# A change to a kernel

A Trainium2 kernel in Tile for eight cores. Each change is traced through the code before it is run; then its result is given, and at the end why.

## The inputs

From the reference program:

~~~python
D_MODEL = 1024
BATCH = 1
SEQ = 1024
DEPTH = 2
N_AB_LAYERS = (DEPTH + 1) // 2
N_C_LAYERS = DEPTH // 2
RG_WIDTH = D_MODEL
RG_BLOCKS = 8
RG_BLOCK_DIM = RG_WIDTH // RG_BLOCKS
RG_CONV = 4
RG_C = 8.0
HG_WIDTH = D_MODEL
HG_HEAD_DIM = 128
HG_HEADS = HG_WIDTH // HG_HEAD_DIM
HG_CHUNK = 64
AB_IN_WIDTH = 2 * RG_WIDTH + 4 * HG_WIDTH
AB_MIX_WIDTH = RG_WIDTH + HG_WIDTH
AB_SPLITS = [RG_WIDTH, 2 * RG_WIDTH, 2 * RG_WIDTH + HG_WIDTH,
             2 * RG_WIDTH + 2 * HG_WIDTH, 2 * RG_WIDTH + 3 * HG_WIDTH]
RW_WIDTH = 2 * D_MODEL
RW_HEAD_DIM = 64
RW_HEADS = RW_WIDTH // RW_HEAD_DIM
RW_LORA = 64
RMS_EPS = 1e-6
GN_EPS = 64e-5
kernel_name = "hybrid_rglru_hgrn2_rwkv7_trunk"
_first_inputs = setup_float32
_narrow_inputs = setup_float32
~~~

The reference program's inputs, by name, type and shape, before any split over the cores:

~~~text
x: bfloat16 [1, 1024, 1024]
ab_norm_g: bfloat16 [1, 1024]
ab_w_in: bfloat16 [1, 1024, 6144]
rg_conv_w: bfloat16 [1, 4, 1024]
rg_conv_b: bfloat16 [1, 1024]
rg_w_a: bfloat16 [1, 8, 128, 128]
rg_b_a: bfloat16 [1, 1024]
rg_w_x: bfloat16 [1, 8, 128, 128]
rg_b_x: bfloat16 [1, 1024]
rg_lambda: bfloat16 [1, 1024]
hg_lb_logits: bfloat16 [2, 1024]
hg_norm_g: bfloat16 [1, 128]
ab_w_out: bfloat16 [1, 2048, 1024]
c_norm_g: bfloat16 [1, 1024]
c_mu: bfloat16 [1, 6, 1024]
c_w_r: bfloat16 [1, 1024, 2048]
c_w_k: bfloat16 [1, 1024, 2048]
c_w_v: bfloat16 [1, 1024, 2048]
c_w_g: bfloat16 [1, 1024, 2048]
c_w0: bfloat16 [1, 2048]
c_w1: bfloat16 [1, 1024, 64]
c_w2: bfloat16 [1, 64, 2048]
c_a0: bfloat16 [1, 2048]
c_a1: bfloat16 [1, 1024, 64]
c_a2: bfloat16 [1, 64, 2048]
c_k_k: bfloat16 [1, 2048]
c_k_a: bfloat16 [1, 2048]
c_r_k: bfloat16 [1, 32, 64]
c_lnx_g: bfloat16 [1, 2048]
c_lnx_b: bfloat16 [1, 2048]
c_w_o: bfloat16 [1, 2048, 1024]
final_g: bfloat16 [1024]
~~~

## The kernel

This version passes the check below. Parts that the changes do not touch are left out, as marked.

~~~python
import math
from contextlib import ExitStack
from concourse import bass, mybir
from concourse import masks as cmasks
from concourse.libnrt import (
    TRN2_NUM_CORES_PER_NODE,
    PhysicalAddress,
    get_dma_mask_from_physical,
    logical_to_physical_core_id,
)
BF = mybir.dt.bfloat16
F32 = mybir.dt.float32
AF = mybir.ActivationFunctionType
OP = mybir.AluOpType
G8 = [list(range(8))]
AX = ("core_a", "core_b", "hbm")
W = 130
NEG = -math.exp(-0.5)
SLOTS = [1, 2, 4, 3, 5, 6, 7]
def input_shard_spec():
    return {
        "rg_conv_w": (None, None, AX),
# ... lines 23 to 43 left out
PA = [
# ... lines 45 to 52 left out
PB = [
# ... lines 54 to 68 left out
            phys = [logical_to_physical_core_id(first + r, arm.node_id_4, trn_type="TRN2") for r in range(8)]
            masks = [get_dma_mask_from_physical(ph, phys[0]) for ph in phys]
            pa = PhysicalAddress.from_phys(phys[0], node_id=arm.node_id_4)
            if rank == 0:
                cc.wait_entry_barrier(synchronizes=[dst[:]])
                for r in SLOTS:
                    cc.wait_inc(cc.sems[r - 1], bin(masks[r]).count("1"), acquire=[dst[:, r]])
            else:
                cc.remote_dma(
                    dst[:, rank, :],
                    src[:],
                    remote_sem=cc.sems[rank - 1],
                    pid=pa.pnc,
                    routing_id=pa.rid,
                    dma_engine_mask=masks[rank],
                )
def flat_rows(ap, n):
    nd = len(ap.shape)
    f = ap[tuple(slice(None) for _ in range(nd))].flatten()
    return f.rearrange("(r f) -> r f", r=n)
def kernel(tc, ins, outs):
    nc = tc.nc
    V, S, P, T = nc.vector, nc.scalar, nc.gpsimd, nc.tensor
    pid = nc.partition_id()
    E = mybir.EngineType
    CORE3 = {E.Activation, E.DVE, E.PE, E.Pool}
    def mm(out, lhsT, rhs, start=True, stop=True):
        T.matmul(out, lhsT, rhs, start=start, stop=stop, skip_group_check=True)
    def act(out, in_, func, bias=None, scale=1.0, accum_out=None):
        kw = {}
        if bias is not None:
            kw["bias"] = bias
        if accum_out is not None:
            kw["accum_out"] = accum_out
        S.activation(out, in_, func, scale=scale, **kw)
    def ln_exp():
        S.preload_act_table_set("natural_log_exp_and_others")
    def exp_tanh():
        S.preload_act_table_set("exp_and_others")
    def warm(ps, src, n):
        for _ in range(n):
            mm(ps, ident[:], src)
    def flat(x):
        return x.rearrange("p a b -> p (a b)")
    def blk(x):
        return x.rearrange("p (c t) -> p c t", c=8)
    def blk4(x):
        return x.rearrange("p (c t) -> p c t", c=4)
    def a2a(out, in_, pattern, after=None):
        with tc.collective(replica_groups=G8, shared_outs=[out], sems=1) as cc:
            (recv,) = cc.sems
            inc = cc.remote_dma_broadcast_einops(out, in_, remote_sem=recv, **pattern)
            if after is not None:
                after()
            cc.wait_inc(recv, inc, acquire=[out])
    AG = dict(repeat="R p a f -> S p a R f")
    H = [slice(0, 512), slice(512, 1024)]
    HB = [slice(0, 4), slice(4, 8)]
    st_all = ExitStack()
    with st_all:
        cp = st_all.enter_context(tc.sbuf_pool(name="const", bufs=1))
        rp = st_all.enter_context(tc.sbuf_pool(name="rlong", bufs=1, side="right"))
        wg_ = st_all.enter_context(tc.sbuf_pool(name="wg", bufs=1))
        hstk, wstk, ostk = ExitStack(), ExitStack(), ExitStack()
        hp = hstk.enter_context(tc.sbuf_pool(name="hp", bufs=1, side="right"))
        wp = wstk.enter_context(tc.sbuf_pool(name="wts", bufs=1))
        wop = ostk.enter_context(tc.sbuf_pool(name="wop", bufs=1))
        ident = cp.tile([128, 128], BF, name="ident")
        prowA = cp.tile([128, 128], BF, name="prowA")
        prowB = cp.tile([128, 128], BF, name="prowB")
        eps = cp.tile([128, 6], F32, name="eps")
        wrk = [wp.tile([128, 8, 256], BF, name=f"wrk{i}") for i in range(3)]
        wrk.append(wg_.tile([128, 8, 256], BF, name="wrk3"))
        lora1 = wp.tile([128, 8, 128], BF, name="lora1")
        lora2 = wp.tile([128, 256], BF, name="lora2")
        wab = wp.tile([128, 2, 128], BF, name="wab")
        wout = wop.tile([128, 16, 1024], BF, name="wout")
        xown = hp.tile([128, 1024], BF, name="xown")
        xh = hp.tile([8, 1024], BF, name="xh")
        esel = hp.tile([8, W], BF, name="esel")
        ish = hp.tile([128, W], BF, name="ish")
        yg = hp.tile([128, 2, 8, W], BF, name="yg")
        DM = hp.tile([128, 32, 128], BF, name="DM")
        DI = {2: 0, 1: 8, 4: 16, 0: 24}
        hT = rp.tile([128, 8, W], BF, name="hT")
        lT = rp.tile([128, 8, 128], BF, name="lT")
        xig = rp.tile([128, 8, 128], BF, name="xig")
        GG = [rp.tile([128, 8], F32, name=f"GG{p}") for p in range(2)]
        hc = rp.tile([128, 16], F32, name="hc")
        m2 = cp.tile([128, 256], BF, name="m2")
        mL = cp.tile([128, 128], BF, name="mL")
        ones = cp.tile([128, 128], BF, name="ones")
        obd = cp.tile([128, 128], BF, name="obd")
        obdh = cp.tile([128, 128], BF, name="obdh")
        cbd = cp.tile([128, 128], BF, name="cbd")
        bdm = cp.tile([128, 2, 128], BF, name="bdm")
        idp = cp.tile([128, 64], BF, name="idp")
        esrc = cp.tile([8, 9], BF, name="esrc")
        PC = {}
        npar = [0, 0]
        for s_, lst in enumerate((PA, PB)):
            for name, n in lst:
                PC[name] = (s_, npar[s_])
                npar[s_] += n
        pcols = [cp.tile([128, npar[s_]], F32, name=f"pcol{s_}") for s_ in range(2)]
        def col(name, i=0, n=1):
            s_, o = PC[name]
            return pcols[s_][:, o + i : o + i + n]
        def diag(out, cols, n):
            P.affine_select(
                out=out,
                in_=cols.unsqueeze(2).broadcast_to([128, n, 128]),
                compare_op=OP.is_equal,
                fill=0.0,
                base=0,
                pattern=[[0, n], [-1, 128]],
                channel_multiplier=1,
            )
        lwstk, hpstk = ExitStack(), ExitStack()
        hph = hpstk.enter_context(tc.psum_pool(name="hph", bufs=1))
        with lwstk:
            lw = lwstk.enter_context(tc.sbuf_pool(name="l1w", bufs=1))
            win = [lw.tile([128, 8, 128], BF, name=f"win{j}") for j in range(6)]
            xnT = lw.tile([128, 8, 8, 128], BF, name="xnT")
            def ldw(j):
                nc.sync.dma_start(
                    out=win[j][:],
                    in_=ins["ab_w_in"][0, :, bass.ds(pid * 128 + j * 1024, 128)].rearrange("(k p) f -> p k f", p=128),
                )
            with (
                tc.sbuf_pool(name="xp", bufs=1) as xp,
                tc.psum_pool(name="xpt", bufs=2) as xps,
                tc.manual_schedule(engines={E.Activation, E.DVE, E.PE, E.Pool, E.SP}),
            ):
                gbc = xp.tile([128, 1024], BF, name="gbc")
                xn = xp.tile([128, 1024], BF, name="xn")
                xo = xp.tile([128, 8, 128], BF, name="xo")
                nc.sync.dma_start(out=xown[:], in_=ins["x"][0, bass.ds(pid * 128, 128), :])
                nc.sync.dma_start(out=gbc[:], in_=ins["ab_norm_g"][0:1, :].broadcast_to([128, 1024]))
                cmasks.make_identity(nc, ident[:])
                P.memset(esrc[:], 0.0)
                P.tensor_copy(esrc[:, 1:9], ident[0:8, 0:8])
                P.memset(esel[:], 0.0)
                P.memset(prowA[:], 0.0)
                for i, v in enumerate((1e-6, 64e-5, 1.0, 1e-18, -math.log(2.0), 0.0)):
                    P.memset(eps[:, i : i + 1], v)
                ln_exp()
# ... lines 216 to 230 left out
                ss = xp.tile([128, 1], F32, name="ss")
                rs = xp.tile([128, 1], F32, name="rs")
                junk = xp.tile([128, 1024], BF, name="junk")
# ... lines 234 to 236 left out
                tps = [xps.tile([128, 4, 128], BF, name="xps") for _ in range(2)]
# ... lines 238 to 243 left out
                wps = xps.tile([128, 512], F32, name="wps")
# ... lines 245 to 247 left out
                def later():
                    P.memset(win[1][0:1, 0, 0:1], 0.0)
# ... lines 250 to 255 left out
                for k in range(4):
# ... lines 257 to 259 left out
                    )
                nc.sync.dma_start(out=lora1[:, :, 0:64], in_=ins["c_w1"][0].rearrange("(k p) f -> p k f", p=128))
                nc.sync.dma_start(out=lora1[:, :, 64:128], in_=ins["c_a1"][0].rearrange("(k p) f -> p k f", p=128))
                nc.sync.dma_start(out=lora2[0:64, :], in_=ins["c_w2"][0])
                nc.sync.dma_start(out=lora2[64:128, :], in_=ins["c_a2"][0])
# ... lines 265 to 277 left out
            hps = [hph.tile([128, 3, W], F32, name=f"hps{i}") for i in range(3)]
            def hview(d):
                return hps[d // 3][:, d % 3, :]
            def hmix(c):
                for d in range(8):
                    for R_ in range(8):
                        mm(hview(d), wout[:, c * 8 + R_, d * 128 : d * 128 + 128], yg[:, c, R_, :], start=False, stop=(R_ == 7 and c == 1))
# ... lines 285 to 288 left out
            ):
                def pt(shape=None, dt=F32):
                    return pp.tile(shape or [128, 512], dt, name="pp")
# ... lines 292 to 294 left out
                dg = lp.tile([128, 4, 128], BF, name="dg")
                diag(dg[:], col("rg_conv_w", 0, 4), 4)
                sc = lp.tile([128, 16], F32, name="sc")
# ... lines 298 to 300 left out
                act(sc[:, 1:2], sc[:, 1:2], AF.Ln, bias=eps[:, 2:3])
                V.tensor_scalar(sc[:, 2:3], lam, -1.0, 0.0, OP.mult, OP.max)
                V.tensor_tensor(sc[:, 6:7], col("hg_lb_logits", 0), col("hg_lb_logits", 1), OP.subtract)
                exp_tanh()
# ... lines 305 to 314 left out
                def proj(j, n):
                    ps = pt()
                    for k in range(8):
                        mm(ps[:], win[j][:, k, :], flat(xnT[:, k])[:, H[n]], start=(k == 0), stop=(k == 7))
                    return ps
# ... lines 320 to 323 left out
                thf = lp.tile([128, 1024], F32, name="thf")
# ... lines 325 to 327 left out
                lf = lp.tile([128, 1024], F32, name="lf")
                ln_exp()
                act(lf[:], thf[:], AF.Ln, scale=sc[:, 8:9], bias=sc[:, 10:11])
                xa = lp.tile([128, 1028], BF, name="xa")
                P.memset(xa[:, 0:4], 0.0)
                ys = lp.tile([128, 2, 8, W], BF, name="ys")
                P.memset(ys[:, :, :, 0:2], 0.0)
                st = lp.tile([128, 8, 128], BF, name="st")
                P.memset(st[:, 0, :], 0.0)
                kf = lp.tile([128, 1024], F32, name="kf")
                cum = lp.tile([128, 1024], F32, name="cum")
# ... lines 339 to 351 left out
                sga = lp.tile([128, 1024], BF, name="sga")
                sgb = lp.tile([128, 1024], BF, name="sgb")
                def silu(dst, n, ps):
                    sg = lp.tile([128, 512], F32, name="sg", tag="sgrr", bufs=2)
                    act(sg[:], ps[:], AF.Tanh, scale=0.5)
                    V.scalar_tensor_tensor(dst[:, H[n]], sg[:], 1.0, ps[:], OP.add, OP.mult)
                xc = lp.tile([128, 1024], BF, name="xc")
# ... lines 359 to 363 left out
                cumn = lp.tile([128, 8, 128], F32, name="cumn")
                cb = blk(cum[:])
                V.tensor_tensor(cumn[:], cb, cb[:, :, 63:64].broadcast_to([128, 8, 128]), OP.subtract)
                gg = lp.tile([128, 8], F32, name="gg")
# ... lines 368 to 370 left out
                thr = lp.tile([128, 1024], F32, name="thr")
                thi = lp.tile([128, 1024], BF, name="thi")
# ... lines 373 to 379 left out
                ep = lp.tile([128, 8, 128], F32, name="ep")
                en = lp.tile([128, 8, 128], F32, name="en")
                tl = lp.tile([128, 1024], F32, name="tl")
                a = lp.tile([128, 1024], F32, name="a", tag="cum")
                asq = lp.tile([128, 1024], F32, name="asq", tag="lf")
                gx = lp.tile([128, 1024], F32, name="gx", tag="thf")
# ... lines 386 to 390 left out
                ki = lp.tile([128, 8, 128], BF, name="ki")
                ke = lp.tile([128, 7, 128], BF, name="ke")
# ... lines 393 to 395 left out
                qd = lp.tile([128, 8, 128], BF, name="qd")
# ... lines 397 to 404 left out
                vn = lp.tile([128, 8, 128], BF, name="vn")
# ... lines 406 to 412 left out
                ken = lp.tile([128, 7, 128], BF, name="ken")
# ... lines 414 to 418 left out
                sT = lp.tile([128, 8, 128], BF, name="sT")
# ... lines 420 to 426 left out
                hsf = lp.tile([128, 1024], F32, name="hsf", tag="lf")
# ... lines 428 to 455 left out
                for c4 in range(2):
                    o2 = lp.tile([128, 512], BF, name="o2", bufs=2)
# ... lines 458 to 460 left out
                    rr = lp.tile([128, 512], F32, name="rr", bufs=2)
# ... lines 462 to 465 left out
                for c4 in range(2):
                    t_ = lp.tile([128, 512], F32, name="t", tag="sgrr", bufs=2)
# ... lines 468 to 481 left out
        lo = hq.tile([128, 128], BF, name="lo")
        xi = {i: hq.tile([128, 8, 128], BF, name=f"xi{i}") for i in (3, 0, 2, 1, 4)}
        xi[5] = xig
        vstk, tstk = ExitStack(), ExitStack()
        XV = {}
        with tc.psum_pool(name="ph", bufs=1) as ph, tc.manual_schedule(engines=CORE3):
# ... lines 488 to 495 left out
            sps = ph.tile([128, 256], F32, name="sps")
            h2 = hq.tile([128, 8, W], BF, name="h2")
# ... lines 498 to 503 left out
            wps2 = ph.tile([128, 4, 128], F32, name="lerp", bufs=3)
            warm(flat(wps2[:]), wout[:, 0, 0:512], 10)
            rsb = hq.tile([128, W], F32, name="rsb")
# ... lines 507 to 509 left out
            u = hq.tile([128, 8, W], BF, name="u")
            dl = hq.tile([128, 8, 128], BF, name="dl")
# ... lines 512 to 515 left out
            def lerp(i, ns=(0, 1)):
                for n in ns:
                    ps = ph.tile([128, 4, 128], F32, name="lerp", bufs=3)
                    for d4 in range(4):
                        d = 4 * n + d4
                        mm(ps[:, d4, :], ident[:], u[:, d, 2:130], start=(d4 == 0), stop=False)
                        mm(ps[:, d4, :], DM[:, DI[i] + d, :], dl[:, d, :], start=False, stop=True)
                    (S.copy if n == 0 else V.tensor_copy)(xi[i][:, HB[n]], ps[:])
            def lerpv(i):
                for d in range(8):
                    V.scalar_tensor_tensor(xi[i][:, d, :], dl[:, d, :], col("c_mu", i * 8 + d), u[:, d, 2:130], OP.mult, OP.add)
# ... lines 527 to 531 left out
            XV[2] = vpb.tile([128, 8, 8, 128], BF, name="xv2")
            XV[0] = vp.tile([128, 8, 8, 128], BF, name="xv0")
            XV[3] = vp.tile([128, 8, 8, 128], BF, name="xv3")
            with tc.collective(replica_groups=G8, shared_outs=[XV[2][:], lT[:], XV[0][:], XV[3][:]], sems=5) as cc:
                incs = {}
                def send(i, out, in_, pattern):
                    incs[i] = cc.remote_dma_broadcast_einops(out, in_, remote_sem=cc.sems[i], **pattern)
                def recv(i, out):
                    cc.wait_inc(cc.sems[i], incs[i], acquire=[out])
# ... lines 541 to 545 left out
                for d in range(8):
                    mm(sps[:, 0:128], lora1[:, d, :], xi[1][:, d, :], start=(d == 0), stop=(d == 7))
                act(lo[0:64, :], sps[0:64, 0:128], AF.Tanh)
                for d in range(8):
                    mm(sps[:, 128:256], lora1[:, d, :], xi[4][:, d, :], start=(d == 0), stop=(d == 7))
                S.copy(lo[64:128, :], sps[64:128, 128:256])
                recv(0, XV[2][:, HB[0]])
# ... lines 553 to 569 left out
        XV[5] = vgp.tile([128, 8, 8, 128], BF, name="xv5")
        el = st_all.enter_context(tc.sbuf_pool(name="el", bufs=1, side="right", reuse_waits="tile"))
        gate = el.tile([128, 2, 1024], BF, name="gate")
        rk = el.tile([128, 2, 1024], BF, name="rk")
        AR = [el.tile([128, 8, 2, 128], BF, name=f"AR{p}") for p in range(2)]
        NB = [el.tile([128, 8, 128], BF, name=f"NB{p}") for p in range(2)]
        KI = [el.tile([128, 8, 128], BF, name=f"KI{p}") for p in range(2)]
        bonv = rk
        VP = el.tile([128, 8, 2, 3, 64], BF, name="VP")
# ... lines 579 to 582 left out
        def proj2(ps, wi, p, xv, n):
            for k in range(8):
                mm(ps[:], wrk[wi][:, k, p * 128 : p * 128 + 128], flat(xv[:, k])[:, H[n]], start=(k == 0), stop=(k == 7))
        def pt2():
            return pp.tile([128, 512], F32, name="pp2")
        def both(name, shape):
            return {(n, p): (tpb if n == 0 else tp).tile(shape, BF, name=f"{name}{n}{p}") for n in range(2) for p in range(2)}
# ... lines 590 to 595 left out
        def kmm(n, p, ks):
            if ks[0] == 0:
                kps[(n, p)] = pt2()
            ps = kps[(n, p)]
            for k in ks:
                mm(ps[:], wrk[0][:, k, p * 128 : p * 128 + 128], flat(XV[2][:, k])[:, H[n]], start=(k == 0), stop=(k == 7))
        def kcopy(n, p):
            S.copy(kr[n, p][:], kps[(n, p)][:])
        def kev(n, p):
            V.tensor_scalar(kk0[n, p][:], kr[n, p][:], col("c_k_k", p), None, OP.mult)
            ksq = tp.tile([128, 512], BF, name="ksq", bufs=2)
            V.tensor_tensor(ksq[:], kk0[n, p][:], kk0[n, p][:], OP.mult)
            return ksq
        def rinv(n, p, ps):
            rl = tp.tile([128, 512], F32, name="rl", bufs=1)
            act(rl[:], ps, AF.Ln)
            act(ri[n, p][:], rl[:], AF.Exp, scale=-0.5)
# ... lines 613 to 615 left out
        def lora_w():
            for p in range(2):
                t_ = tp.tile([128, 1025], F32, name="th", bufs=2)
                V.memset(t_[:, 0:1], 0.0)
                for n in range(2):
                    ps = pt2()
                    mm(ps[:], lora2[0:64, p * 128 : p * 128 + 128], lTf[0:64, H[n]])
                    act(t_[:, 1 + 512 * n : 513 + 512 * n], ps[:], AF.Tanh, bias=hc[:, p : p + 1], scale=0.5)
                th.append(t_)
        def lora_a():
            for n in range(2):
                for p in range(2):
                    ps = pt2()
                    mm(ps[:], lora2[64:128, p * 128 : p * 128 + 128], lTf[64:128, H[n]])
                    act(tha[n, p][:], ps[:], AF.Tanh, bias=hc[:, 2 + p : 3 + p], scale=0.5)
        def wpart(n, p):
# ... lines 632 to 636 left out
            def fa():
                V.tensor_tensor_scan(
                    cum[:, o_ + 1 : o_ + 513],
                    ones[:, 0:1].broadcast_to([128, 512]),
                    cum[:, o_ + 1 : o_ + 513],
                    0.0 if n == 0 else cum[:, 512:513],
                    OP.add,
                    OP.add,
                )
            def fb():
                cb = blk4(cum[:, o_ : o_ + 512])
                mid = cb[:, :, 64:65]
                cn = tp.tile([128, 4, 129], F32, name="cn", bufs=2)
                V.tensor_tensor(cn[:, :, 0:128], cb, mid.broadcast_to([128, 4, 128]), OP.subtract)
                V.tensor_tensor(cn[:, :, 128:129], blk4(cum[:, o_ + 1 : o_ + 513])[:, :, 127:128], mid, OP.subtract)
                ca = blk(cum[:, 0:1024])
                V.tensor_tensor(GG[p][:, g_].unsqueeze(2), ca[:, g1, 64:65], ca[:, g_, 64:65], OP.subtract)
                d_["cn"] = cn
            def fc():
                cn = d_["cn"]
                act(Wp[n, p][:], cn[:], AF.Exp, scale=0.5 * NEG)
                act(Wn[n, p][:], cn[:, :, 1:129], AF.Exp, scale=-0.5 * NEG)
                act(GG[p][:, g_], GG[p][:, g_], AF.Exp, scale=0.5 * NEG)
            return [fa, fb, fc]
        def kpart(n, p):
            hn = H[n]
            d_ = {}
            def f1():
                kk = tp.tile([128, 512], BF, name="kk", bufs=1)
                V.scalar_tensor_tensor(kk[:], ri[n, p][:], 1e12, kk0[n, p][:], OP.min, OP.mult)
                d_["kk"] = kk
            def f2():
                kk = d_["kk"]
                nb = tp.tile([128, 512], BF, name="nb", bufs=1)
                V.tensor_scalar(nb[:], tha[n, p][:], -0.5, -0.5, OP.mult, OP.add)
                V.tensor_tensor(nb[:], nb[:], kk[:], OP.mult)
                V.tensor_tensor(NB[p][:, HB[n]], blk4(nb[:]), Wn[n, p][:], OP.mult)
                V.tensor_tensor(AR[p][:, HB[n], 0, :], blk4(kk[:]), Wp[n, p][:, :, 0:128], OP.mult)
            def f3():
                kaf = tp.tile([128, 512], BF, name="kaf", bufs=2)
                V.tensor_scalar(kaf[:], tha[n, p][:], hc[:, 4 + p : 5 + p], hc[:, 6 + p : 7 + p], OP.mult, OP.add)
                V.tensor_tensor(kaf[:], kr[n, p][:], kaf[:], OP.mult)
                V.tensor_tensor(KI[p][:, HB[n]], blk4(kaf[:]), Wn[n, p][:], OP.mult)
                d_["kaf"] = kaf
            def f4():
                V.tensor_tensor(rk[:, p, hn], rk[:, p, hn], d_["kaf"][:], OP.mult)
            return [f1, f2, f3, f4]
        def vpart(ps, c):
            for j in range(2):
                for k in range(8):
                    mm(ps[:, j, :], XV[3][:, k, c + j, :], wrk[2][:, k, :], start=(j == 0 and k == 0), stop=(k == 7))
            for j in range(2):
                S.copy(VP[:, c + j, :, 0:3:2, :], ps[:, j, :].rearrange("p (a h v) -> p a h v", a=2, h=2))
        def run(fs_):
            for f in fs_:
                f()
# ... lines 693 to 712 left out
        for p in range(2):
            kcopy(1, p)
        kq = [kpart(0, p) for p in range(2)]
        run(kq[0][0:2] + kq[1][0:2])
        rps = [pt2() for _ in range(2)]
        for p in range(2):
            proj2(rps[p], 1, p, XV[0], 0)
        for p in range(2):
            V.tensor_tensor(AR[p][:, HB[0], 1, :], blk4(rps[p][:]), Wp[0, p][:, :, 1:129], OP.mult)
            act(rk[:, p, H[0]], rps[p][:], AF.Copy, scale=col("c_r_k", p))
        for p in range(2):
            run(kq[p][2:4])
        for c in (0, 2):
            vpart(pp.tile([128, 2, 256], F32, name="pp2"), c)
        pstk.close()
        tstk.close()
        wo2 = st_all.enter_context(tc.sbuf_pool(name="wo2", bufs=1, side="right"))
        oT = wo2.tile([128, 2, 8, 128], BF, name="oT")
        yT = wo2.tile([128, 2, 1024], BF, name="yT")
        NPQ = 3
        PQ = [[wo2.tile([128, 2, 2, 128], BF, name=f"PQ{i}{h}") for h in range(2)] for i in range(NPQ)]
        for i in range(NPQ):
            for h in range(2):
                P.memset(PQ[i][h][:], 0.0)
        St = wo2.tile([128, 2, 2, 128], BF, name="St")
        P.memset(St[:, 0], 0.0)
        late = {}
        def load_late():
            vstk.close()
            wstk.close()
            wo3 = st_all.enter_context(tc.sbuf_pool(name="wo3", bufs=1))
            wo = wo3.tile([128, 16, 1024], BF, name="wo")
            for k in range(4):
                nc.sync.dma_start(
                    out=wo[:, 4 * k : 4 * k + 4, :],
                    in_=ins["c_w_o"][0, 512 * k : 512 * k + 512, :].rearrange("(k p) f -> p k f", p=128),
                )
            fgb = wo3.tile([128, 1024], BF, name="fgb")
            nc.sync.dma_start(out=fgb[:], in_=ins["final_g"][:].unsqueeze(0).broadcast_to([128, 1024]))
            og = wo3.tile([128, 2, 8, 128], BF, name="og")
            fin = wo3.tile([128, 8, 1024], BF, name="fin_")
            late.update(pool=wo3, wo=wo, fgb=fgb, og=og, fin=fin)
        with (
            tc.sbuf_pool(name="ck", bufs=3, side="right") as ck,
            tc.psum_pool(name="pr", bufs=3) as prp,
            tc.psum_pool(name="ps", bufs=5) as psp,
            tc.manual_schedule(engines=CORE3),
        ):
            B = [dict() for _ in range(8)]
            m2b = m2[:].unsqueeze(1).broadcast_to([128, 2, 256])
            mLb = mL[:].unsqueeze(1).broadcast_to([128, 2, 128])
            load = [0.0, 0.0]
            def pick(n):
                ca, cd = 50 + n * 0.84, 65 + n * 1.04
                if load[0] + ca <= load[1] + cd:
                    load[0] += ca
                    return 0
                load[1] += cd
                return 1
            def ev(out, in_, n):
                (S.copy if pick(n) == 0 else V.tensor_copy)(out, in_)
            def dve(n):
                load[1] += 65 + n * 1.04
            def hs(h):
                return slice(h * 64, h * 64 + 64)
            def vwin(c, p, h):
                return VP[:, c, p, h : h + 2, :].rearrange("p a b -> p (a b)")
            def pre(c):
                b = B[c]
                def s12(h, which):
                    def f():
                        key = "M1" if which == 0 else "M2"
                        if key not in b:
                            b[key] = ck.tile([128, 2, 2, 256], BF, name=key, bufs=5)
                        src = NB if which == 0 else KI
                        s = psp.tile([128, 2, 256], F32, name="ps")
                        for p in range(2):
                            mm(s[:, p, :], src[p][hs(h), c, :], AR[p][hs(h), c].rearrange("p a b -> p (a b)"), start=(p == 0))
                        dst = b[key][:, :, h]
                        if pick(512) == 0:
                            S.copy(dst, s[:])
                            P.affine_select(
                                out=dst.rearrange("p a (q t) -> p a q t", q=2),
                                in_=dst.rearrange("p a (q t) -> p a q t", q=2),
                                compare_op=OP.is_ge,
                                fill=0.0,
                                base=-1,
                                pattern=[[0, 2], [1, 2], [1, 128]],
                                channel_multiplier=-1,
                            )
                        else:
                            V.tensor_tensor(dst, s[:], m2b, OP.mult)
                    return f
                def s3(h):
                    def f():
                        if "X" not in b:
                            b["X"] = ck.tile([128, 2, 2, 128], BF, name="X", bufs=5)
                        s = psp.tile([128, 2, 128], F32, name="ps")
                        for p in range(2):
                            mm(s[:, p, :], AR[p][hs(h), c, 0, :], NB[p][hs(h), c, :], start=(p == 0))
                        V.tensor_tensor(b["X"][:, :, h], s[:], mLb, OP.mult)
                        dve(256)
                    return f
                def dgf():
                    b["dg"] = ck.tile([128, 2, 128], BF, name="dg", bufs=5)
                    for p in range(2):
                        diag(b["dg"][:, p : p + 1, :], GG[p][:, c : c + 1], 1)
                def bkf():
                    b["BK"] = ck.tile([128, 2, 2, 128], BF, name="BK", bufs=5)
                    s = psp.tile([128, 2, 2, 128], F32, name="ps")
                    for p in range(2):
                        mm(s[:, p, 0, :], NB[p][:, c, :], b["dg"][:, p, :], start=(p == 0))
                        mm(s[:, p, 1, :], KI[p][:, c, :], b["dg"][:, p, :], start=False)
                    ev(b["BK"][:], s[:], 512)
                return [s12(0, 0), s3(0), s12(1, 0), s3(1), s12(0, 1), s12(1, 1)], ([bkf] if c < 7 else []), dgf
            GB = [(p, h, b_, slice(64 * b_, 64 * b_ + 64)) for p in range(2) for h in range(2) for b_ in range(2)]
            def xq(b, p, h, r):
                return b["SQ"][r, 0, 2 * p + h, :] if "SQ" in b else b["X"][r, p, h, r]
            def xtq(b, p, h, r):
                return b["SQ"][r, 1, 2 * p + h, :] if "SQ" in b else b["M1"][r, p, h, r]
            def level_a(c, lev):
                b = B[c]
                if lev < 5:
                    s = psp.tile([128, 2, 4, 64], F32, name="ps")
                    for p, h, b_, r in GB:
                        mm(s[r, 0, 2 * p + h, :], xtq(b, p, h, r), xq(b, p, h, r), start=(p == 0 and h == 0))
                    if lev < 4:
                        for p, h, b_, r in GB:
                            mm(s[r, 1, 2 * p + h, :], xq(b, p, h, r), xtq(b, p, h, r), start=False)
                    SQ = ck.tile([128, 2, 4, 64], BF, name="SQ", bufs=9)
                    if lev < 4:
                        ev(SQ[:], s[:], 512)
                    else:
                        ev(SQ[:, 0], s[:, 0], 256)
                    b["SQn"] = SQ
                elif lev == 5:
                    R = psp.tile([128, 2, 2, 128], F32, name="ps")
                    for p in range(2):
                        mm(R[:, p, :, 0:64], AR[p][:, c, 0, :], ident[:], start=(p == 0), stop=False)
                    for p in range(2):
                        for h in range(2):
                            mm(R[:, p, h, 64:128], b["M2"][:, p, h, 0:128], VP[:, c, p, 2 * h, :], start=False)
                    b["Rs"] = ck.tile([128, 2, 2, 128], BF, name="Rs", bufs=4)
                    ev(b["Rs"][:], R[:], 512)
                else:
                    top, bot = slice(0, 64), slice(64, 128)
                    L, Rs = b["TT"], b["Rs"]
                    Y = psp.tile([128, 2, 2, 128], F32, name="ps")
                    G = psp.tile([128, 4, 64], F32, name="ps")
                    for p in range(2):
                        for h in range(2):
                            g = 2 * p + h
                            mm(Y[top, p, h, :], L[top, g, :], Rs[top, p, h, :], start=(g == 0))
                            mm(G[top, g, :], b["X"][bot, p, h, top], L[bot, g, :], start=(g == 0))
                    ev(Rs[top], Y[top], 512)
                    ev(L[top], G[top], 256)
                    b["Y"] = Y
            def level_b(c, lev):
                b = B[c]
                if lev < 6:
                    if lev == 0:
                        b["T"] = prp.tile([128, 4, 64], F32, name="T")
                    T_ = b["T"]
                    for p, h, b_, r in GB:
                        if lev == 0:
                            mm(T_[r, 2 * p + h, :], ident[r, r], idp[r, :], start=(p == 0 and h == 0), stop=False)
                        mm(T_[r, 2 * p + h, :], xq(b, p, h, r), idp[r, :] if lev == 0 else b["TT"][r, 2 * p + h, :], start=False, stop=(lev == 5))
                    TT = ck.tile([128, 4, 64], BF, name="TT", bufs=8)
                    ev(TT[:], T_[:], 256)
                    b["TT"] = TT
                    if lev < 5:
                        b["SQ"] = b["SQn"]
                else:
                    L, Rs, Y = b["TT"], b["Rs"], b["Y"]
                    bot = slice(64, 128)
                    for p in range(2):
                        for h in range(2):
                            mm(Y[bot, p, h, :], L[:, 2 * p + h, :], Rs[:, p, h, :], start=(p == 0 and h == 0))
                    pq_ = PQ[c % NPQ]
                    b["PQ"] = pq_
                    for h in range(2):
                        ev(pq_[h][:, :, :, h * 64 : h * 64 + 64], Y[:, :, h].rearrange("p a (b d) -> p a b d", b=2), 256)
            def post(c):
                b = B[c]
                def zf():
                    pq_ = b["PQ"]
                    z = psp.tile([128, 2, 128], F32, name="ps")
                    for p in range(2):
                        for h in range(2):
                            mm(z[:, p, :], pq_[h][:, p, 0, :], b["M1"][:, p, h, 128:256], start=(h == 0), stop=(h == 1))
                    b["Z"] = ck.tile([128, 2, 128], BF, name="Z")
                    for p in range(2):
                        V.tensor_tensor(b["Z"][:, p], z[:, p], AR[p][:, c, 1, :], OP.add)
                        dve(128)
                def mf():
                    pq_ = b["PQ"]
                    mt = psp.tile([128, 2, 128], F32, name="ps")
                    for p in range(2):
                        for h in range(2):
                            mm(mt[:, p, h * 64 : h * 64 + 64], pq_[h][:, p, 0, :], b["BK"][:, p, 0, h * 64 : h * 64 + 64], start=(p == 0 and h == 0), stop=True)
                    b["MT"] = ck.tile([128, 2, 128], BF, name="MT")
                    V.tensor_tensor(b["MT"][:], mt[:], b["dg"][:], OP.add)
                    dve(256)
                def sf():
                    pq_ = b["PQ"]
                    s_ = St[:, c % 2]
                    if c < 7:
                        sn = psp.tile([128, 2, 128], F32, name="ps")
                        for p in range(2):
                            for h in range(2):
                                mm(sn[:, p, hs(h)], b["BK"][:, p, 1, :], VP[:, c, p, 2 * h, :], start=(h == 0), stop=False)
                                mm(sn[:, p, hs(h)], b["BK"][:, p, 0, :], pq_[h][:, p, 1, hs(h)], start=False, stop=False)
                            mm(sn[:, p, :], b["MT"][:, p, :], s_[:, p, :], start=False, stop=True)
                        V.tensor_tensor(St[:, (c + 1) % 2], sn[:], bdm[:], OP.mult)
                        dve(256)
                def yf():
                    pq_ = b["PQ"]
                    s_ = St[:, c % 2]
                    y = psp.tile([128, 2, 128], F32, name="ps")
                    for p in range(2):
                        for h in range(2):
                            mm(y[:, p, :], vwin(c, p, h), b["M2"][:, p, h, 128:256], start=(h == 0), stop=False)
                            mm(y[:, p, :], pq_[h][:, p, 1, :], b["M1"][:, p, h, 128:256], start=False, stop=False)
                        mm(y[:, p, :], s_[:, p, :], b["Z"][:, p, :], start=False, stop=True)
                    ev(yT[:, :, c * 128 : c * 128 + 128], y[:], 256)
                return ([mf, zf, sf, yf]) if c < 7 else [zf, yf]
            def gpart(p, n):
                d_ = {}
                def f(j):
                    def g_():
                        if j == 0:
                            d_["ps"] = psp.tile([128, 512], F32, name="ps")
                        ps = d_["ps"]
                        for k in range(2 * j, 2 * j + 2):
                            mm(ps[:], wrk[3][:, k, p * 128 : p * 128 + 128], flat(XV[5][:, k])[:, H[n]], start=(k == 0), stop=(k == 7))
                        if j == 3:
                            sg = late["pool"].tile([128, 512], F32, name="sg", bufs=1)
                            act(sg[:], ps[:], AF.Tanh, scale=0.5)
                            load[0] += 478
                            V.scalar_tensor_tensor(gate[:, p, H[n]], sg[:], 1.0, ps[:], OP.add, OP.mult)
                            dve(512)
                    return g_
                return [f(j) for j in range(4)]
            def bonus(p, n):
                d_ = {}
                def fa():
                    vt_ps = psp.tile([128, 4, 128], F32, name="ps")
                    for c4 in range(4):
                        c = 4 * n + c4
                        mm(vt_ps[:, c4, :], vwin(c, p, 0), ident[:], start=(c4 == 0), stop=False)
                        mm(vt_ps[:, c4, :], vwin(c, p, 1), ident[:], start=False, stop=True)
                    d_["vt"] = late["pool"].tile([128, 512], BF, name="vt", bufs=2)
                    ev(d_["vt"][:], flat(vt_ps[:]), 512)
                def fb():
                    ps2 = psp.tile([128, 512], F32, name="ps")
                    mm(ps2[:], obdh[:], rk[:, p, H[n]])
                    V.tensor_tensor(bonv[:, p, H[n]], ps2[:], d_["vt"][:], OP.mult)
                    dve(512)
                return [fa, fb]
            def gn(c0, nc_):
# ... lines 973 to 975 left out
                def fa():
                    yc = psp.tile([128, 2, w_], F32, name="ps")
                    for p in range(2):
                        mm(yc[:, p, :], cbd[:], yT[:, p, sl], start=(p == 0))
                    y2 = late["pool"].tile([128, 2, w_], BF, name="y2", bufs=1)
                    act(y2[:], yc[:], AF.Square)
                    load[0] += 478
                    d_.update(yc=yc, y2=y2)
                def fb():
                    vs = psp.tile([128, 2 * w_], F32, name="ps")
                    mm(vs[:], obd[:], flat(d_["y2"][:]))
                    rl = late["pool"].tile([128, 2, w_], F32, name="rlg", bufs=1)
                    act(flat(rl[:]), vs[:], AF.Ln, scale=1.0 / 64, bias=eps[:, 1:2])
                    act(rl[:], rl[:], AF.Exp, scale=-0.5)
                    load[0] += 1000
                    yn = late["pool"].tile([128, 2, w_], BF, name="yn", bufs=1)
                    V.tensor_tensor(yn[:], d_["yc"][:], rl[:], OP.mult)
                    dve(512)
                    d_["yn"] = yn
                def fc():
                    yn = d_["yn"]
                    for p in range(2):
                        V.tensor_scalar(yn[:, p], yn[:, p], hc[:, 8 + p : 9 + p], hc[:, 10 + p : 11 + p], OP.mult, OP.add)
                    V.tensor_tensor(yn[:], yn[:], bonv[:, :, sl], OP.add)
                    V.tensor_tensor(oT[:, :, c0 : c0 + nc_, :], yn[:].rearrange("p a (b c) -> p a b c", b=nc_), gate[:, :, sl].rearrange("p a (b c) -> p a b c", b=nc_), OP.mult)
                    load[1] += 1200
                return [fa, fb, fc]
            start = [0, 2, 4, 6, 9, 11, 13, 15]
            queue = []
            def put(fs_, step):
                queue.extend((step * 6, f) for f in fs_)
# ... lines 1007 to 1009 left out
            def vlate(c):
                d_ = {}
                def f(j):
                    def g_():
                        if j == 0:
                            d_["ps"] = psp.tile([128, 2, 256], F32, name="ps")
                        ps = d_["ps"]
                        for k in range(4 * (j % 2), 4 * (j % 2) + 4):
                            mm(ps[:, j // 2, :], XV[3][:, k, c + j // 2, :], wrk[2][:, k, :], start=(j == 0 and k == 0), stop=(k == 7))
                        if j == 3:
                            for i in range(2):
                                S.copy(VP[:, c + i, :, 0:3:2, :], ps[:, i, :].rearrange("p (a h v) -> p a h v", a=2, h=2))
                                load[0] += 264
                    return g_
                return [f(j) for j in range(4)]
            def dl_(f, ns_a, ns_d):
                def g_():
                    load[0] += ns_a
                    load[1] += ns_d
                    f()
                return g_
            def kpre(p):
                d_ = {}
                def fa():
                    d_["ksq"] = kev(1, p)
                def fb():
                    ps = psp.tile([128, 512], F32, name="ps")
                    mm(ps[:], obd[:], d_["ksq"][:])
                    rinv(1, p, ps[:])
                return [dl_(fa, 0, 600), dl_(fb, 1000, 0)]
            kp = [[dl_(f, 0, w_) for f, w_ in zip(kpart(1, p), (600, 1200, 1000, 335))] for p in range(2)]
            kr_ = [kpre(p) for p in range(2)]
            ww = [[dl_(f, a_, b_) for f, a_, b_ in zip(wpart(1, p), (0, 0, 1100), (1180, 800, 0))] for p in range(2)]
            for c in range(3):
                pres[c][2]()
            p2, p3 = pres[2][0], pres[3][0]
            put([ww[0][0], p2[0], ww[0][1], p2[1], kr_[0][0], p2[2], ww[0][2], p2[3], kr_[0][1], p2[4], ww[1][0], p2[5], kr_[1][0]], start[2] - 1)
            put([ww[1][1]] + pres[0][1] + [kr_[1][1], ww[1][2]] + pres[1][1] + p3, start[3] - 1)
            def rlate(p):
                d_ = {}
                def f(j):
                    def g_():
                        if j == 0:
                            d_["ps"] = psp.tile([128, 512], F32, name="ps")
                        ps = d_["ps"]
                        for k in range(2 * j, 2 * j + 2):
                            mm(ps[:], wrk[1][:, k, p * 128 : p * 128 + 128], flat(XV[0][:, k])[:, H[1]], start=(k == 0), stop=(k == 7))
                        if j == 3:
                            act(rk[:, p, H[1]], ps[:], AF.Copy, scale=col("c_r_k", p))
                            V.tensor_tensor(AR[p][:, HB[1], 1, :], blk4(ps[:]), Wp[1, p][:, :, 1:129], OP.mult)
                            load[0] += 571
                            dve(512)
                    return g_
                return [f(j) for j in range(4)]
            def inter(a_, b_):
                n_ = [((i + 0.5) / len(x), k, f) for k, x in enumerate((a_, b_)) for i, f in enumerate(x)]
                return [f for _, _, f in sorted(n_, key=lambda t: t[:2])]
            rl0, rl1 = rlate(0), rlate(1)
            put(inter(kp[0][0:3] + kp[1][0:3], vlate(4) + rl0), start[4] - 2)
            put(rl1[0:2] + [kp[0][3], pres[3][2]] + rl1[2:4] + [kp[1][3], pres[4][2]], start[4] - 2)
            put(pres[4][0] + pres[2][1], start[4] - 1)
            put(inter(vlate(6), [pres[5][2]] + pres[5][0] + pres[3][1]), start[5] - 1)
            gs = gpart(0, 0) + gpart(1, 0) + gpart(0, 1) + gpart(1, 1)
            put([load_late, exp_tanh] + inter(gs, pres[4][1] + [pres[6][2]] + pres[6][0]) + [ln_exp], start[6] - 1)
            ba, bb = bonus(0, 0), bonus(1, 0)
            put([ba[0], bb[0], pres[5][1][0], ba[1], bb[1], lambda: enable(0)], start[7] - 1)
            put(pres[7][0], start[7] - 1)
            bc, bd = bonus(0, 1), bonus(1, 1)
            put([bc[0], bd[0], pres[6][1][0], bc[1], bd[1], lambda: enable(1)], start[7] + 2)
            nstep = start[7] + 7
            done = [0]
            q1 = []
            last1 = [-99]
            posted, enabled = set(), set()
            groups = [(0, 2), (2, 2), (4, 2), (6, 1)]
            def try_gn():
                while groups:
                    c0, n_ = groups[0]
                    if (c0 + n_ - 1) in posted and (c0 // 4) in enabled:
                        groups.pop(0)
                        fa, fb, fc = gn(c0, n_)
                        q1.extend([(1, fa), (3, fb), (3, fc)])
                    else:
                        return
            def enable(n):
                enabled.add(n)
                try_gn()
            def pop(pos):
                if q1 and pos - last1[0] >= q1[0][0]:
                    last1[0] = pos
                    q1.pop(0)[1]()
                cnt, best = 0, 0
                for dl_, _ in queue:
                    cnt += 1
                    left = max(1, dl_ - pos)
                    best = max(best, -(-cnt // left))
                for _ in range(best):
                    if queue:
                        queue.pop(0)[1]()
            for step in range(nstep):
                act_c = [c for c in range(8) if start[c] <= step < start[c] + 7]
                pos = step * 6
                for c in act_c:
                    level_a(c, step - start[c])
                    level_b(c, step - start[c])
                for i, c in enumerate(act_c):
                    pop(pos + 2 * i)
                    pop(pos + 2 * i + 1)
                    if step == start[c] + 6:
                        fs_ = post(c)
                        q1.extend(zip((1, 1, 2, 1) if c < 7 else (1, 2), fs_))
                        posted.add(c)
                        try_gn()
            for _, f in queue:
                f()
            for _, f in q1:
                f()
            assert not groups
            for f in gn(7, 1):
                f()
        wo, fgb, og = late["wo"], late["fgb"], late["og"]
        fin_ = late["fin"]
        a2a(og[:], oT[:], dict(rearrange="R p c S f -> S p c R f"))
        with (
            tc.psum_pool(name="po", bufs=1) as po,
            tc.sbuf_pool(name="fin", bufs=1) as fp,
            tc.manual_schedule(engines=CORE3),
        ):
            fo = [po.tile([128, 512], F32, name=f"fo{n}") for n in range(2)]
            fs = fp.tile([128, 2], F32, name="fs")
            mine = fp.tile([128, 1024], BF, name="mine")
            for n in range(2):
                for d in range(4):
                    mm(fo[n][:, d * 128 : d * 128 + 128], hT[:, n * 4 + d, 2:W], ident[:], start=(d == 0), stop=False)
            wps = po.tile([128, 512], F32, name="wps")
            warm(wps[:], wo[:, 0, 0:512], 10)
            for n in range(2):
                for R in range(8):
                    for p in range(2):
                        mm(fo[n][:], og[:, p, R, :], wo[:, 2 * R + p, H[n]], start=False, stop=(R == 7 and p == 1))
                jk = fp.tile([128, 512], BF, name="jk", bufs=2)
                act(jk[:], fo[n][:], AF.Square, accum_out=fs[:, n : n + 1])
            f1 = fp.tile([128, 1], F32, name="f1")
            V.tensor_tensor(f1[:], fs[:, 0:1], fs[:, 1:2], OP.add)
            f2 = fp.tile([128, 1], F32, name="f2")
            act(f2[:], f1[:], AF.Ln, scale=1.0 / 1024, bias=eps[:, 0:1])
            act(f2[:], f2[:], AF.Exp, scale=-0.5)
            for n in range(2):
                V.scalar_tensor_tensor(mine[:, H[n]], fo[n][:], f2[:], fgb[:, H[n]], OP.mult, OP.mult)
            rows = outs[0][0].rearrange("(r p) f -> p r f", p=128)
            nc.sync.dma_start(out=rows[:, 0], in_=mine[:])
            gather0(tc, fin_, mine)
            with tc.If(pid == 0):
                for r in SLOTS:
                    nc.sync.dma_start(out=rows[:, r], in_=fin_[:, r])
~~~

## The check

Each version is built for the chip and then run in the instruction-level simulator with its race detector on. The run must end, and the outputs must be finite and agree with the reference within bounds. A version can fail by a data race, a semaphore race, a deadlock, NaN or inf, wrong values, a read of memory that it has not written, or a refusal by the build. The simulator fills memory that was never written with NaN and refuses most reads of bytes that still belong to an earlier tile. Tile gives a tile its slot at its first write; tiles of one tag take their slots in the order in which the code first writes them, while other ready work may be reordered; a deadlock over slots is found when the kernel is built.

## Change 1, to the kernel above

~~~diff
--- before.py
+++ after.py
@@ -139,7 +139,7 @@
         eps = cp.tile([128, 6], F32, name="eps")
         wrk = [wp.tile([128, 8, 256], BF, name=f"wrk{i}") for i in range(3)]
         wrk.append(wg_.tile([128, 8, 256], BF, name="wrk3"))
-        lora1 = wp.tile([128, 8, 128], BF, name="lora1")
+        lora1 = hp.tile([128, 8, 128], BF, name="lora1")
         lora2 = wp.tile([128, 256], BF, name="lora2")
         wab = wp.tile([128, 2, 128], BF, name="wab")
         wout = wop.tile([128, 16, 1024], BF, name="wout")
@@ -783,7 +783,7 @@
                     def f():
                         key = "M1" if which == 0 else "M2"
                         if key not in b:
-                            b[key] = ck.tile([128, 2, 2, 256], BF, name=key, bufs=5)
+                            b[key] = ck.tile([128, 2, 2, 256], BF, name=key, bufs=6)
                         src = NB if which == 0 else KI
                         s = psp.tile([128, 2, 256], F32, name="ps")
                         for p in range(2):
@@ -839,7 +839,7 @@
                     if lev < 4:
                         for p, h, b_, r in GB:
                             mm(s[r, 1, 2 * p + h, :], xq(b, p, h, r), xtq(b, p, h, r), start=False)
-                    SQ = ck.tile([128, 2, 4, 64], BF, name="SQ", bufs=9)
+                    SQ = ck.tile([128, 2, 4, 64], BF, name="SQ", bufs=8)
                     if lev < 4:
                         ev(SQ[:], s[:], 512)
                     else:
@@ -877,7 +877,7 @@
                         if lev == 0:
                             mm(T_[r, 2 * p + h, :], ident[r, r], idp[r, :], start=(p == 0 and h == 0), stop=False)
                         mm(T_[r, 2 * p + h, :], xq(b, p, h, r), idp[r, :] if lev == 0 else b["TT"][r, 2 * p + h, :], start=False, stop=(lev == 5))
-                    TT = ck.tile([128, 4, 64], BF, name="TT", bufs=8)
+                    TT = ck.tile([128, 4, 64], BF, name="TT", bufs=7)
                     ev(TT[:], T_[:], 256)
                     b["TT"] = TT
                     if lev < 5:
@@ -1109,6 +1109,8 @@
             for step in range(nstep):
                 act_c = [c for c in range(8) if start[c] <= step < start[c] + 7]
                 pos = step * 6
+                top_ = max(load)
+                load[:] = [max(l_, top_ - 400) for l_ in load]
                 for c in act_c:
                     level_a(c, step - start[c])
                     level_b(c, step - start[c])
~~~

### Trace

1. The diff, hunk by hunk.
 - `lora1` ([128, 8, 128] BF, 2048 B per partition) moves from pool `wp` (left) to `hp` (right).
 - Tags `M1` and `M2` (2048 B each) go from 5 slots to 6.
 - Tag `SQ` (1024 B) goes from 9 to 8.
 - Tag `TT` (512 B) goes from 8 to 7.
 - At the top of each `step`, the lower entry of `load` is raised to at least `max(load) - 400`. This list only steers `pick`. No semaphore or PSUM shape changes.

2. Is `lora1` written before it is read, and is `hp` still open at the reads? The writers are the two DMAs `out=lora1[:, :, 0:64]` and `[:, :, 64:128]`, which together cover all 128 columns; `hp` is entered at the start. The readers are `mm(sps[:, 0:128], lora1[:, d, :], xi[1]...)` and the same with `xi[4]`. `DI` holds keys 1 and 4, and `lerp` for those reads `DM`, also an `hp` tile. The printed lines show no `hstk.close()` before these readers; the close lies in omitted lines. No fault is visible.

3. Does the move change space while `hp` is open? `wp` and `hp` are both open from the start, so the left side loses 2048 B and the right gains 2048 B. After `hp` closes, 2048 B fewer are held until `wstk.close()`. The early peak is unchanged.

4. Does the `ck` growth fit? Delta: 2 x 2048 - 1024 - 512 = +2560 B.
 New `ck`: M1 and M2 24576, X 5120, dg 2560, BK 5120, SQ 8192, Rs 4096, TT 3584, Z and MT 3072, in all 56320 B.
 Before `load_late`, the rest is: `cp` about 3264 plus `pcols`; wrk3 4096; `wp` 13312; XV[0] and XV[3] 32768; XV[5] 16384; `rp` 6304; `el` 30720; `wo2` 15360. The `tp` tiles come to about 32900 if six names go through `both`.
 The sum is near 211500 B plus a few hundred for `pcols`. The Trainium skill's SBUF page gives about 208 KiB usable, 212992 B. The lists `PA` and `PB` and some `tp` names are left out, so the total is not exact. Relative to the passing version this phase grows by 2560 - 2048 = 512 B. It fits by this count, with about 1 KiB to spare.

5. After `load_late`, `wp` and the vstk pools are gone and `wo3` holds 32768 + 2048 + 4096 + 16384 + 2048 + 2048 + 1024 + 2048 + 1024 = 63488 B. The sum is near 196 KB, so the full +2560 fits there.

6. Can 8 `SQ` slots deadlock? A tile is written in `level_a` at levels 0 to 4, and last read in `level_b` one step later, through `xq`.
 Step 0: one tile. Step 4: chunks at levels 4, 2, 0; two carried in, peak three or four. Step 6: levels 6, 4, 2, 0; two carried in. Step 9: chunks 2, 3, 4 at levels 5, 3, 0. Step 15: chunks 4, 5, 6, 7 at levels 6, 4, 2, 0. Step 20: chunk 7 at level 5 makes none. At most about four live; the waited-for readers stand earlier in program order. Eight suffice.

7. Can 7 `TT` slots deadlock? Each chunk keeps one tile from level 0 until `Y[bot...]` at level 6. Step 6 has four chunks: three carried, and chunk 3 adds one, so about four. Step 19 has chunks 6 and 7 only. Seven suffice.

8. Does a reused slot expose stale bytes? At level 4, `ev(SQ[:, 0], s[:, 0], 256)` writes only half. Level 5 reads `b["SQ"][r, 0, ...]`, index 0, and `level_a` at level 5 reads no `SQ`. `TT` is written whole, and `M1`/`M2` by `h` = 0 and 1. Closed.

9. What does the `load` clamp change? With load [1000, 3000] it becomes [2600, 3000]; the closures see it because `load[:]` mutates in place. Different `pick` results swap `S.copy` with `V.tensor_copy`, or copy plus `P.affine_select` with multiplication by `m2b`. Both branches are ACT or DVE reads of PSUM, and Pool touches only the SBUF `dst`. Could the swap alter a wait order? `pop`, `q1` and `queue` never read `load`, so matmul and tile order are the same; only the evacuating engine differs, and dependencies are generated per access.

10. Are the masks equal on both paths? The affine condition is `-1 + q + t - partition >= 0`: strict for q = 0, inclusive for q = 1. The construction of `m2` is left out; both branches already served arbitrary chunks, so each must carry this mask.

11. No fault was found. The riskiest access is the `lora1` read under `hp`; `lerp` needing `DM` from that pool for `xi[1]` and `xi[4]` supports its lifetime. The remaining risk is the thin space margin. The forecast is a pass.

Verdict before the run: it passes the check (chance of passing: 86 in 100).

### Result

The version passed the check.

## Why change 1 passed

A near version deadlocked:

~~~text
concourse.bass_interp.DeadlockException: Deadlock detected!
Tile M1_2364 (needed by I-2368, InstTensorCopy from kernel.py::793) is waiting for a slot of tag 'M1' (without tag= or offset=, a tile's tag is its name) of pool 'ck' (bufs=5); all of that tag's slots are held by M1_1349, M1_1427, M1_1656, M1_1922, M1_2088.
Tile ps_2470 (needed by I-2471, InstMatmult from kernel.py::96) is waiting for a slot of tag 'ps' (without tag= or offset=, a tile's tag is its name) of pool 'ps' (bufs=5); all of that tag's slots are held by ps_2361, ps_2365, ps_2384, ps_2403, ps_2432.
If the tiles on a line above must be live at the same time, raise bufs= for their tag or give some of them another tag.
[cut]
~~~

From that version to this one:

~~~diff
--- before.py
+++ after.py
@@ -140,5 +140,5 @@
         wrk = [wp.tile([128, 8, 256], BF, name=f"wrk{i}") for i in range(3)]
         wrk.append(wg_.tile([128, 8, 256], BF, name="wrk3"))
-        lora1 = wp.tile([128, 8, 128], BF, name="lora1")
+        lora1 = hp.tile([128, 8, 128], BF, name="lora1")
         lora2 = wp.tile([128, 256], BF, name="lora2")
         wab = wp.tile([128, 2, 128], BF, name="wab")
@@ -784,5 +784,5 @@
                         key = "M1" if which == 0 else "M2"
                         if key not in b:
-                            b[key] = ck.tile([128, 2, 2, 256], BF, name=key, bufs=5)
+                            b[key] = ck.tile([128, 2, 2, 256], BF, name=key, bufs=6)
                         src = NB if which == 0 else KI
                         s = psp.tile([128, 2, 256], F32, name="ps")
@@ -840,5 +840,5 @@
                         for p, h, b_, r in GB:
                             mm(s[r, 1, 2 * p + h, :], xq(b, p, h, r), xtq(b, p, h, r), start=False)
-                    SQ = ck.tile([128, 2, 4, 64], BF, name="SQ", bufs=9)
+                    SQ = ck.tile([128, 2, 4, 64], BF, name="SQ", bufs=8)
                     if lev < 4:
                         ev(SQ[:], s[:], 512)
@@ -878,5 +878,5 @@
                             mm(T_[r, 2 * p + h, :], ident[r, r], idp[r, :], start=(p == 0 and h == 0), stop=False)
                         mm(T_[r, 2 * p + h, :], xq(b, p, h, r), idp[r, :] if lev == 0 else b["TT"][r, 2 * p + h, :], start=False, stop=(lev == 5))
-                    TT = ck.tile([128, 4, 64], BF, name="TT", bufs=8)
+                    TT = ck.tile([128, 4, 64], BF, name="TT", bufs=7)
                     ev(TT[:], T_[:], 256)
                     b["TT"] = TT
~~~

The weak place is `M1`'s slot count. Counting `pop` over the printed `put` calls (lines 1007 to 1009 are left out), chunk 5's first `s12` is item 56 of `queue` and comes off at position 39 of step 6. `post(0)` enters `q1` just before position 38. Its `yf`, the last reader of chunk 0's `M1`, comes off at position 42. So the sixth `M1` is first written before the oldest one is finished.

With five slots that write waits. The near version's message shows the next such write, likely chunk 6's (item 75, at position 52, before `yf` of chunk 1 at position 54): `M1_2364`, needed by an InstTensorCopy (by kind, the `S.copy(dst, s[:])` branch), finds all five slots held, likely by chunks 1 to 5. Its source, likely `ps_2365`, stays in PSUM, and a later matmul waits for one of five `ps` slots. Tiles drained behind the blocked copy, likely, never free them.

`b[key] = ck.tile([128, 2, 2, 256], BF, name=key, bufs=6)` gives chunk 5 a free slot. Chunk 6's first `M1` is item 75, after `yf` of chunk 0.

The near version equals the original kernel plus the `load` clamp. Program order there is the same, so what protected five slots was likely which engine `pick` gave the evacuations. The rule, slots handed out in order of first write, comes from the stated check; the full slots come from the message.

On a chip. No chip run of this version is shown, and a pass in the simulator leaves that open.

The trace in hindsight. The pass was forecast, but the deciding risk was never counted: steps 6 and 7 run `SQ` and `TT` by hand and no step does so for `M1`, though step 1 lists its rise to six. Step 9 notes that "only the evacuating engine differs", which leaves out the `P.affine_select` that goes with the `S.copy(dst, s[:])` branch, and does not ask whether a blocked engine holds up `ps` tiles. Its own question, "Could the swap alter a wait order?", is in effect answered no, and that is false: the clamp alone turned the original kernel, which passes, into the near version, which deadlocks.

Step 11 is false in "The riskiest access is the `lora1` read" and "The remaining risk is the thin space margin": five `M1` slots deadlocked, and six are what this version relies on. The byte sums for `ck`, 56320, and `wo3`, 63488, recount correctly. Step 4's total used a guess at the `both` names, and steps 2 and 10 rested on left-out lines; the pass settles that space suffices and `lora1` stays valid.

To carry over. When a change shifts which in-order engine evacuates PSUM, count for each rotating tag whether a new tile's first write precedes the oldest holder's last reader in program order, even for tags whose slot count was raised.
